# A change to a kernel

A Trainium2 kernel in Tile for eight cores. Each change is traced through the code before it is run; then its result is given, and at the end why.

## The inputs

From the reference program:

~~~python
D_MODEL = 2048
BATCH = 1
SEQ = 256
DEPTH = 1
CHUNK = 64
HG_HEADS = 8
HG_DK = 128
HG_DV = 128
HG_WIDTH = HG_HEADS * HG_DV
AT_HEADS = 16
AT_DH = 64
AT_WIDTH = AT_HEADS * AT_DH
LEFT_CHUNKS = 8
BAND = (LEFT_CHUNKS + 1) * CHUNK
REL_CLIP = 256
N_REL = 2 * REL_CLIP + 1
D_FF = 4 * D_MODEL
N_BRANCH = 2
EPS = 1e-6
D_IN = 4 * HG_WIDTH + 3 * AT_WIDTH + N_BRANCH * D_MODEL
SPLIT_POINTS = (HG_WIDTH, 2 * HG_WIDTH, 3 * HG_WIDTH, 4 * HG_WIDTH,
                4 * HG_WIDTH + AT_WIDTH, 4 * HG_WIDTH + 2 * AT_WIDTH, 4 * HG_WIDTH + 3 * AT_WIDTH)
kernel_name = "hybrid_hgrn2_chunkattn_gated_block"
_drawn_inputs = setup_float32
def setup_float32(seed: int = 0) -> dict:
    key = jax.random.key(0)
    ks = jax.random.split(key, 13)
    f32 = jnp.float32
    x = jax.random.normal(ks[0], (BATCH, SEQ, D_MODEL), f32)
    w_in = jax.random.normal(ks[1], (DEPTH, D_MODEL, D_IN), f32) * D_MODEL ** -0.5
    lb_logits = jax.random.normal(ks[2], (DEPTH + 1, HG_WIDTH), f32)
    hg_norm_w = 1.0 + 0.02 * jax.random.normal(ks[3], (DEPTH, HG_DV), f32)
    rel_bias = 0.1 * jax.random.normal(ks[4], (DEPTH, AT_HEADS, N_REL), f32)
    w_branch_a = jax.random.normal(ks[5], (DEPTH, HG_WIDTH, D_MODEL), f32) * HG_WIDTH ** -0.5
    w_branch_b = jax.random.normal(ks[6], (DEPTH, AT_WIDTH, D_MODEL), f32) * AT_WIDTH ** -0.5
    w_out = jax.random.normal(ks[7], (DEPTH, D_MODEL, D_MODEL), f32) * D_MODEL ** -0.5
    norm_mix_w = 1.0 + 0.02 * jax.random.normal(ks[8], (DEPTH, D_MODEL), f32)
    norm_mlp_w = 1.0 + 0.02 * jax.random.normal(ks[9], (DEPTH, D_MODEL), f32)
    w_up = jax.random.normal(ks[10], (DEPTH, D_MODEL, D_FF), f32) * D_MODEL ** -0.5
    w_down = jax.random.normal(ks[11], (DEPTH, D_FF, D_MODEL), f32) * D_FF ** -0.5
    norm_final_w = 1.0 + 0.02 * jax.random.normal(ks[12], (D_MODEL,), f32)
    return {"x": x, "w_in": w_in, "lb_logits": lb_logits, "hg_norm_w": hg_norm_w,
            "rel_bias": rel_bias, "w_branch_a": w_branch_a, "w_branch_b": w_branch_b,
            "w_out": w_out, "norm_mix_w": norm_mix_w, "norm_mlp_w": norm_mlp_w,
            "w_up": w_up, "w_down": w_down, "norm_final_w": norm_final_w}
def setup_float32(seed=0):
    import zlib
    import numpy as np
    out = dict(_drawn_inputs(seed))
    spreads = {}
    factors = {'hg_norm_w': 21.624,
     'rel_bias': 44.645,
     'norm_mix_w': 5.431,
     'norm_mlp_w': 14.59,
     'norm_final_w': 24.835}
    for name, (base, spread) in spreads.items():
        noise = np.random.default_rng([zlib.crc32(name.encode()), seed]).standard_normal(out[name].shape)
        drawn = base * np.exp(spread * noise) if base else spread * noise
        out[name] = __import__('jax').numpy.asarray(drawn.astype(out[name].dtype))
    for name, factor in factors.items():
        out[name] = (out[name] * factor).astype(out[name].dtype)
    return out
def setup_inputs():
    return {k: jnp.asarray(v).astype(jnp.bfloat16) for k, v in setup_float32(0).items()}
~~~

## The kernel

This version passes the check below. Parts that the changes do not touch are left out, as marked.

~~~python
import numpy as np
import concourse.bass as bass
import concourse.tile as tile
from concourse import mybir
AX8 = ("core_a", "core_b", "hbm")
BF = mybir.dt.bfloat16
F32 = mybir.dt.float32
ACT = mybir.ActivationFunctionType
ALU = mybir.AluOpType
AXX = mybir.AxisListType.X
EPS = 1e-6
NEG = -1.0e30
# ... lines 13 to 20 left out
def level_masks():
    s = np.arange(128)[:, None] % 32
    t = np.arange(32)[None, :]
    out = [(s == t)]
    for m in (1, 2, 4, 8, 16):
        x = s ^ t
        out.append((x >= m) & (x < 2 * m) & (t > s))
    return np.stack(out, axis=1).astype(np.float32)
def attn_mask():
    t = np.arange(128)[:, None]
    s = np.arange(128)[None, :]
    return np.where((t < 64) & (s >= 64), NEG, 0.0).astype(np.float32)
def kernel(tc: tile.TileContext, ins: dict, outs: list) -> None:
    nc = tc.nc
    pid = nc.partition_id()
    G = [list(range(8))]
# ... lines 37 to 43 stand in the diff
    def load(out, in_, lag=3):
        d = nc.sync.dma_start(out=out, in_=in_)
        if lag and len(dmas) >= lag:
            tc.add_manual_dep(
                d.ins,
                dmas[-lag].ins.name,
                mybir.DependencyInfo(mybir.DependencyClass.Sync, mybir.DependencyReason.DATA),
                reason="throttle",
            )
        dmas.append(d)
        return d
    import contextlib
    early = contextlib.ExitStack()
# ... lines 57 to 73 stand in the diff
        wo = W.tile([128, 16, 256], BF, name="wo")
# ... lines 75 to 97 stand in the diff
                out=R[:, j, :],
                in_=bass.AP(rb, hp * 2052 + j * 513 + 129, [[1, 128], [1, 256]]),
            )
        for j in range(2):
            for kk in range(2):
                load(wg[j][:, kk * 8:(kk + 1) * 8, :], win_r[:, kk * 8:(kk + 1) * 8, bass.ds(pid * 256 + 7168 + 2048 * j, 256)])
        load(wab[0][:], ins["w_branch_a"][0].rearrange("(k p) n -> p k n", p=128))
        load(wab[1][:], ins["w_branch_b"][0].rearrange("(k p) n -> p k n", p=128))
        wor = ins["w_out"][0].rearrange("(k p) n -> p k n", p=128)
        for kk in range(2):
            load(wo[:, kk * 8:(kk + 1) * 8, :], wor[:, kk * 8:(kk + 1) * 8, :])
        nc.sync.dma_start(
            out=wfin[:],
            in_=ins["norm_final_w"].rearrange("(c s f) -> c s f", s=8, f=64)[:, bass.ds(pid, 1), :]
            .rearrange("c s f -> (s c) f").partition_broadcast(128) if False else
            bass.AP(ins["norm_final_w"], pid * 64, [[0, 128], [512, 4], [1, 64]]),
# ... lines 114 to 131 stand in the diff
                s = cc.sems[sem_i[0]]
                sem_i[0] += 1
                if a2a:
                    inc = cc.remote_dma_broadcast_einops(dst, src, remote_sem=s, rearrange="R p S f -> S p R f")
# ... lines 136 to 147 stand in the diff
                    for t in range(2):
                        nc.tensor.transpose(
                            pt[:, i, t * 128:(t + 1) * 128],
# ... lines 151 to 167 stand in the diff
            nc.vector.tensor_scalar(out=ms[:], in0=ss[:], scalar1=1.0 / 2048, scalar2=EPS, op0=ALU.mult, op1=ALU.add)
            rstd = C.tile([128, 2], F32, name="rstd")
            nc.gpsimd.tensor_tensor(rstd[:], ms[:], nhalf[:, 0:2], ALU.pow)
# ... lines 171 to 190 stand in the diff
                    for k in range(16):
                        nc.tensor.matmul(ps[:, h, :], lhsT=w[:, k, h * 128:(h + 1) * 128], rhs=xT[:, k, :], start=(k == 0), stop=(k == 15))
                return ps
            def proj_tok(w):
                ps = PS.tile([128, 2, 256], F32, name="ps", tag="mm")
                for t in range(2):
                    for k in range(16):
# ... lines 198 to 209 stand in the diff
                for t in range(2):
                    nc.scalar.activation(v[:, t, :], ps[:, t, :], ACT.Copy, scale=rstd[:, t:t + 1])
                return v
            with tc.If(pid < 4) as cond:
# ... lines 214 to 324 stand in the diff
                    sg = T.tile([128, 2, 256], F32, name="sg")
# ... lines 326 to 342 stand in the diff
                    for ab in range(2):
                        sl = slice(64 * ab, 64 * ab + 64)
                        nc.vector.scalar_tensor_tensor(out=qz[sl, ab, :, :], in0=ps[sl, :, :], scalar=0.125, in1=bc(rbc[sl, :, :], [64, 2, 256]), op0=ALU.mult, op1=ALU.mult)
                    v = value(T)
                    pT = T.tile([128, 4, 3, 128], BF, name="pT")
                    for hh in range(4):
                        pair, ab = hh // 2, hh % 2
                        s_ = PS.tile([128, 384], F32, name="s_", tag="sc")
                        nc.tensor.matmul(s_[:, 0:128], lhsT=qz[:, ab, pair, 0:128], rhs=kT[:, pair, 0:128], start=True, stop=False)
                        nc.tensor.matmul(s_[:, 0:128], lhsT=R[:, hh, 0:128], rhs=anti, start=False, stop=False)
                        nc.tensor.matmul(s_[:, 0:128], lhsT=ident, rhs=amask, start=False, stop=True)
                        nc.tensor.matmul(s_[:, 128:384], lhsT=qz[:, ab, pair, 128:256], rhs=kT[:, pair, :], start=True, stop=False)
                        nc.tensor.matmul(s_[:, 128:256], lhsT=R[:, hh, 128:256], rhs=anti, start=False, stop=False)
                        nc.tensor.matmul(s_[:, 256:384], lhsT=R[:, hh, 0:128], rhs=anti, start=False, stop=False)
                        nc.tensor.matmul(s_[:, 256:384], lhsT=ident, rhs=amask, start=False, stop=True)
# ... lines 358 to 360 left out
                        for t, sl in enumerate((slice(0, 128), slice(128, 384))):
                            nc.vector.tensor_reduce(nm[:, t:t + 1], s_[:, sl], AXX, ALU.max, negate=True)
                            nc.scalar.activation(p[:, sl], s_[:, sl], ACT.Exp, bias=nm[:, t:t + 1], accum_out=sm[:, t:t + 1])
                        ri = T.tile([128, 2], F32, name=f"ri{hh}")
                        nc.vector.reciprocal(ri[:], sm[:])
                        for t, sl in enumerate((slice(0, 128), slice(128, 384))):
                            nc.vector.tensor_scalar(out=p[:, sl], in0=p[:, sl], scalar1=ri[:, t:t + 1], scalar2=None, op0=ALU.mult)
                        pp = PS.tile([128, 3, 128], BF, name="pp", tag="sc")
                        for i in range(3):
                            nc.tensor.transpose(pp[:, i, :], p[:, i * 128:(i + 1) * 128], ident)
                        nc.scalar.activation(pT[:, hh, :, :], pp[:], ACT.Copy)
                    po = PS.tile([128, 2, 256], F32, name="po", tag="sc")
                    for hh in range(4):
                        pair, ab = hh // 2, hh % 2
                        sl = slice(64 * ab, 64 * ab + 64)
                        c0 = 64 * hh
                        nc.tensor.matmul(po[sl, pair, :], lhsT=v[:, 0, c0:c0 + 64], rhs=pT[:, hh, 0:2, :].rearrange("p a b -> p (a b)"), start=True, stop=False)
# ... lines 378 to 393 stand in the diff
                    for j in range(2):
                        for k in range(8):
# ... lines 396 to 407 stand in the diff
                for j in range(2):
                    jc = slice(j * 128, (j + 1) * 128)
                    for k in range(16):
                        nc.tensor.matmul(ps[:, j, :], lhsT=wo[:, k, jc], rhs=mAll[t][:, k // 2, k % 2, :], start=(k == 0), stop=False)
                    nc.tensor.matmul(ps[:, j, :], lhsT=xs[:, t, jc], rhs=ident, start=False, stop=True)
                hsend = C.tile([128, 2, 128], BF, name=f"hsend{t}")
                nc.vector.tensor_copy(hsend[:], ps[:])
                hsq = C.tile([128, 2, 128], BF, name=f"hsq{t}")
                nc.scalar.activation(hsq[:], ps[:], ACT.Square)
                exchange(hAll[t][:].rearrange("p r a b -> p r (a b)"), hsend[:].rearrange("p a b -> p (a b)"))
                pq = PS.tile([128, 1], F32, name="pq", tag="sc")
                for j in range(2):
                    nc.tensor.matmul(pq[:], lhsT=hsq[:, j, :], rhs=onesb[:], start=(j == 0), stop=(j == 1))
                sqs = C.tile([128, 2], F32, name=f"sqs{t}")
                nc.vector.memset(sqs[:], 0.0)
                nc.vector.tensor_copy(sqs[:, 0:1], pq[:])
                exchange(sAll[t][:], sqs[:])
            for t in range(2):
                st = C.tile([128, 1], F32, name=f"st{t}")
                nc.vector.tensor_reduce(st[:], sAll[t][:].rearrange("p r a -> p (r a)"), AXX, ALU.add)
# ... lines 428 to 439 stand in the diff
                    nc.vector.tensor_scalar(out=wu[c][:, k, :], in0=wu[c][:, k, :], scalar1=wmf[:, k:k + 1], scalar2=None, op0=ALU.mult)
                for t in range(2):
                    ps = PS.tile([128, 2, 128], F32, name="pu", tag="mm")
# ... lines 443 to 495 stand in the diff
~~~

## The check

Each version is built for the chip and then run in the instruction-level simulator with its race detector on. The run must end, and the outputs must be finite and agree with the reference within bounds. A version can fail by a data race, a semaphore race, a deadlock, NaN or inf, wrong values, a read of memory that it has not written, or a refusal by the build. The simulator fills memory that was never written with NaN and refuses most reads of bytes that still belong to an earlier tile. Tile gives a tile its slot at its first write; tiles of one tag take their slots in the order in which the code first writes them, while other ready work may be reordered; a deadlock over slots is found when the kernel is built. The race detector takes semaphore waits and drains, with what follows from them, as order. Queue order serves between TensorE's matmuls and transposes, except in the row-tile case below; on another engine it does not order a compute instruction's write after an earlier compute instruction's read, whatever the distance. It also counts as data races, when nothing orders them, two engines on one PSUM bank and 32-partition quadrant, reads included; two matmuls from different row tiles of one tiling mode into one bank and quadrant; and two Pool instructions in which different Q7 cores both read or both write the same 16 partitions, the cores being counted from each operand's start partition. A wait on an engine's compute instruction covers its earlier compute instructions. Most reads of SBUF or PSUM bytes last written under another tensor's name are refused, padding included.

## Change 1, to the kernel above

~~~diff
--- before.py
+++ after.py
@@ -37,7 +37,7 @@
     def bc(ap, shape):
         return ap.broadcast_to(shape)
     consts_np = np.concatenate(
-        [np.eye(128), np.eye(128)[::-1], attn_mask(), level_masks().reshape(128, 192)], axis=1
+        [np.eye(128)[::-1], attn_mask(), level_masks().reshape(128, 192)], axis=1
     ).astype(np.float32)
     ctab = nc.inline_tensor(consts_np, name="ctab")
     dmas = []
@@ -57,17 +57,20 @@
     with tc.sbuf_pool(name="W", bufs=1) as W, tc.sbuf_pool(name="C", bufs=1) as C, \
             tc.psum_pool(name="PS", bufs=4) as PS:
         E = early.enter_context(tc.sbuf_pool(name="E", bufs=1))
-        rows = C.tile([23, 128], BF, name="rows")
+        rows = C.tile([16, 128], BF, name="rows")
         x = E.tile([128, 2, 2048], BF, name="x")
-        cst = C.tile([128, 576], BF, name="cst")
+        cst = C.tile([128, 448], BF, name="cst")
+        identb = C.tile([128, 128], BF, name="identb")
+        warm = C.tile([128, 256], BF, name="warm")
+        rows2 = C.tile([21, 128], BF, name="rows2")
         identf = C.tile([128, 128], F32, name="identf")
         onesf = C.tile([128, 128], F32, name="onesf")
         onesb = C.tile([128, 1], BF, name="onesb")
         nhalf = C.tile([128, 4], F32, name="nhalf")
-        ident = cst[:, 0:128]
-        anti = cst[:, 128:256]
-        amask = cst[:, 256:384]
-        lmask = cst[:, 384:576].rearrange("p (l t) -> p l t", l=6)
+        ident = identb[:]
+        anti = cst[:, 0:128]
+        amask = cst[:, 128:256]
+        lmask = cst[:, 256:448].rearrange("p (l t) -> p l t", l=6)
         pcs = [E.tile([128, 16, 256], BF, name=f"pc{j}") for j in range(4)]
         wg = [E.tile([128, 16, 256], BF, name=f"wg{j}") for j in range(2)]
         wab = [W.tile([128, 8, 256], BF, name=f"wab{j}") for j in range(2)]
@@ -75,23 +78,31 @@
         wu = [W.tile([128, 16, 256], BF, name=f"wu{j}") for j in range(4)]
         R = C.tile([128, 4, 256], BF, name="R")
         wfin = C.tile([128, 4, 64], BF, name="wfin")
+        nc.vector.memset(warm[:], 0.0)
+        nc.gpsimd.memset(identb[:], 0.0)
+        nc.gpsimd.affine_select(out=identb[:], in_=identb[:], compare_op=ALU.not_equal, fill=1.0, base=0, pattern=[[-1, 128]], channel_multiplier=1)
+        nc.vector.memset(onesf[:], 1.0)
+        nc.vector.memset(onesb[:], 1.0)
+        nc.vector.memset(nhalf[:], -0.5)
+        epst = C.tile([128, 1], F32, name="epst")
+        nc.vector.memset(epst[:], EPS)
         w_in = ins["w_in"][0]
         load(rows[0:16, :], ins["norm_mix_w"][0].rearrange("(k p) -> k p", p=128), 0)
-        nc.gpsimd.dma_start(out=cst[:], in_=ctab[:, :])
         xr = ins["x"][0].rearrange("(t p) d -> p t d", p=128)
         for c in range(4):
             load(x[:, :, c * 512:(c + 1) * 512], xr[:, :, c * 512:(c + 1) * 512], 0)
         hp = pid % 4
         grp = pid // 4
-        nc.sync.dma_start(out=rows[16:18, :], in_=ins["norm_mlp_w"][0, bass.ds(pid * 256, 256)].rearrange("(k p) -> k p", p=128))
-        nc.sync.dma_start(out=rows[18:19, :], in_=ins["hg_norm_w"][:, :])
-        nc.sync.dma_start(out=rows[19:21, :], in_=ins["lb_logits"][0, bass.ds(hp * 256, 256)].rearrange("(k p) -> k p", p=128))
-        nc.sync.dma_start(out=rows[21:23, :], in_=ins["lb_logits"][1, bass.ds(hp * 256, 256)].rearrange("(k p) -> k p", p=128))
+        nc.sync.dma_start(out=rows2[0:16, :], in_=ins["norm_mlp_w"][0].rearrange("(k p) -> k p", p=128))
+        nc.sync.dma_start(out=rows2[16:17, :], in_=ins["hg_norm_w"][:, :])
+        nc.sync.dma_start(out=rows2[17:19, :], in_=ins["lb_logits"][0, bass.ds(hp * 256, 256)].rearrange("(k p) -> k p", p=128))
+        nc.sync.dma_start(out=rows2[19:21, :], in_=ins["lb_logits"][1, bass.ds(hp * 256, 256)].rearrange("(k p) -> k p", p=128))
         base = grp * 4096 + hp * 256
         win_r = w_in.rearrange("(k p) n -> p k n", p=128)
         for j, o in enumerate((1024, 0, 2048, 3072)):
             for kk in range(2):
                 load(pcs[j][:, kk * 8:(kk + 1) * 8, :], win_r[:, kk * 8:(kk + 1) * 8, bass.ds(base + o, 256)])
+        nc.gpsimd.dma_start(out=cst[:], in_=ctab[:, :])
         rb = ins["rel_bias"]
         for j in range(4):
             nc.sync.dma_start(
@@ -114,18 +125,15 @@
         )
         wur = ins["w_up"][0].rearrange("(k p) n -> p k n", p=128)
         for j in range(4):
-            for kk in range(2):
-                load(wu[j][:, kk * 8:(kk + 1) * 8, :], wur[:, kk * 8:(kk + 1) * 8, j * 256:(j + 1) * 256])
-        nc.vector.memset(onesf[:], 1.0)
-        nc.vector.memset(onesb[:], 1.0)
-        nc.vector.memset(nhalf[:], -0.5)
+            for kk in range(4):
+                load(wu[j][:, kk * 4:(kk + 1) * 4, :], wur[:, kk * 4:(kk + 1) * 4, j * 256:(j + 1) * 256])
         yAll = [C.tile([128, 8, 2, 128], BF, name=f"yAll{t}") for t in range(2)]
         mAll = [C.tile([128, 8, 2, 128], BF, name=f"mAll{t}") for t in range(2)]
         hAll = [C.tile([128, 8, 2, 128], BF, name=f"hAll{t}") for t in range(2)]
         sAll = [C.tile([128, 8, 2], F32, name=f"sAll{t}") for t in range(2)]
         rAll = [[C.tile([128, 8, 64], BF, name=f"rAll{t}_{c}") for c in range(4)] for t in range(2)]
-        gAll = [[C.tile([128, 8, 33], F32, name=f"gAll{t}_{c}") for c in range(4)] for t in range(2)]
-        shared = [a[:] for a in yAll + mAll + hAll + sAll + rAll[0] + rAll[1] + gAll[0] + gAll[1]]
+        gAll = [C.tile([128, 4, 8, 33], F32, name=f"gAll{t}") for t in range(2)]
+        shared = [a[:] for a in yAll + mAll + hAll + sAll + rAll[0] + rAll[1] + gAll]
         with tc.collective(replica_groups=G, shared_outs=shared, sems=24) as cc:
             sem_i = [0]
             def exchange(dst, src, a2a=False):
@@ -136,12 +144,15 @@
                 else:
                     inc = cc.remote_dma_broadcast_einops(dst, src, remote_sem=s, repeat="R p f -> S p R f")
                 cc.wait_inc(s, inc, acquire=[dst])
-            nc.vector.tensor_copy(identf[:], ident)
-            vecs = C.tile([128, 23], F32, name="vecs")
+            pw = PS.tile([128, 256], F32, name="pw", tag="sc")
+            for i in range(16):
+                nc.tensor.matmul(pw[:], lhsT=warm[:, 0:128], rhs=warm[:], start=True, stop=True)
+            vecs = C.tile([128, 16], F32, name="vecs")
             pv_ = PS.tile([128, 16], BF, name="pv_", tag="sc")
-            nc.tensor.transpose(pv_[:], rows[0:16, :], ident[0:16, 0:16])
-            nc.vector.tensor_copy(vecs[:, 0:16], pv_[:])
+            nc.tensor.transpose(pv_[:], rows[:], ident[0:16, 0:16])
+            nc.vector.tensor_copy(vecs[:], pv_[:])
             xT = E.tile([128, 16, 256], BF, name="xT")
+            lastv = lasta = None
             for c in range(4):
                 pt = PS.tile([128, 4, 256], BF, name="pt", tag="mm")
                 for i in range(4):
@@ -151,17 +162,19 @@
                             x[:, t, (c * 4 + i) * 128:(c * 4 + i + 1) * 128], ident)
                 for i in range(4):
                     d = c * 4 + i
-                    if i % 2 == 0:
-                        nc.vector.tensor_scalar(out=xT[:, d, :], in0=pt[:, i, :], scalar1=vecs[:, d:d + 1], scalar2=None, op0=ALU.mult)
+                    if i == 3 or (i == 1 and c % 2 == 0):
+                        lasta = nc.scalar.activation(xT[:, d, :], pt[:, i, :], ACT.Copy, scale=vecs[:, d:d + 1])
                     else:
-                        nc.scalar.activation(xT[:, d, :], pt[:, i, :], ACT.Copy, scale=vecs[:, d:d + 1])
+                        lastv = nc.vector.tensor_scalar(out=xT[:, d, :], in0=pt[:, i, :], scalar1=vecs[:, d:d + 1], scalar2=None, op0=ALU.mult)
             ss4 = C.tile([128, 2, 4], F32, name="ss4")
-            for c in range(4):
-                cs = slice(c * 512, (c + 1) * 512)
-                jk0 = E.tile([128, 512], BF, name="jk0")
-                jk1 = E.tile([128, 512], BF, name="jk1")
-                nc.scalar.activation(jk0[:], x[:, 0, cs], ACT.Square, accum_out=ss4[:, 0, c:c + 1])
-                nc.vector.scalar_tensor_tensor(out=jk1[:], in0=x[:, 1, cs], scalar=1.0, in1=x[:, 1, cs], op0=ALU.mult, op1=ALU.mult, accum_out=ss4[:, 1, c:c + 1])
+            with tc.issue_after(lasta.ins), tc.issue_after(lastv.ins):
+                for c in range(4):
+                    cs = slice(c * 512, (c + 1) * 512)
+                    jk0 = E.tile([128, 512], BF, name="jk0")
+                    jk1 = E.tile([128, 512], BF, name="jk1")
+                    nc.scalar.activation(jk0[:], x[:, 0, cs], ACT.Square, accum_out=ss4[:, 0, c:c + 1])
+                    nc.vector.scalar_tensor_tensor(out=jk1[:], in0=x[:, 1, cs], scalar=1.0, in1=x[:, 1, cs], op0=ALU.mult, op1=ALU.mult, accum_out=ss4[:, 1, c:c + 1])
+                nc.vector.tensor_copy(identf[:], ident)
             ss = C.tile([128, 2], F32, name="ss")
             nc.vector.tensor_reduce(ss[:], ss4[:], AXX, ALU.add)
             ms = C.tile([128, 2], F32, name="ms")
@@ -171,20 +184,21 @@
             dg = C.tile([128, 2, 128], F32, name="dg")
             for t in range(2):
                 nc.vector.tensor_scalar(out=dg[:, t, :], in0=identf[:], scalar1=rstd[:, t:t + 1], scalar2=None, op0=ALU.mult)
-            pr = PS.tile([128, 256], F32, name="pr", tag="sc")
-            nc.tensor.matmul(pr[:], lhsT=onesf[:], rhs=dg[:].rearrange("p a b -> p (a b)"), start=True, stop=True)
             rbc = C.tile([128, 1, 256], F32, name="rbc")
-            nc.scalar.activation(rbc[:, 0, :], pr[:], ACT.Copy)
-            pv2 = PS.tile([128, 24], BF, name="pv2", tag="sc")
-            nc.tensor.transpose(pv2[:, 0:23], rows[:], ident[0:23, 0:23])
-            vec2 = C.tile([128, 7], F32, name="vec2")
-            nc.vector.tensor_copy(vec2[:], pv2[:, 16:23])
-            wml = vec2[:, 0:2]
-            hgw = vec2[:, 2:3]
+            vec2 = C.tile([128, 21], F32, name="vec2")
+            wmf = vec2[:, 0:16]
+            hgw = vec2[:, 16:17]
+            def bcast_stats():
+                pr = PS.tile([128, 256], F32, name="pr", tag="sc")
+                nc.tensor.matmul(pr[:], lhsT=onesf[:], rhs=dg[:].rearrange("p a b -> p (a b)"), start=True, stop=True)
+                nc.scalar.activation(rbc[:, 0, :], pr[:], ACT.Copy)
+                pv2 = PS.tile([128, 22], BF, name="pv2", tag="sc")
+                nc.tensor.transpose(pv2[:, 0:21], rows2[:], ident[0:21, 0:21])
+                nc.vector.tensor_copy(vec2[:], pv2[:, 0:21])
             xs = C.tile([128, 2, 256], BF, name="xs")
             nc.gpsimd.tensor_copy(xs[:], x[:, :, bass.ds(pid * 256, 256)])
             ysend = [C.tile([128, 2, 128], BF, name=f"ysend{t}") for t in range(2)]
-            gate = [C.tile([128, 2, 256], BF, name=f"gate{j}") for j in range(2)]
+            gate = [C.tile([128, 2, 2, 128], BF, name=f"gate{t}") for t in range(2)]
             def proj_T(w):
                 ps = PS.tile([128, 2, 256], F32, name="ps", tag="mm")
                 for h in range(2):
@@ -198,12 +212,16 @@
                         nc.tensor.matmul(ps[:, t, :], lhsT=xT[:, k, t * 128:(t + 1) * 128], rhs=w[:, k, :], start=(k == 0), stop=(k == 15))
                 return ps
             rb2 = bc(rbc[:], [128, 2, 256])
-            def gates(T):
+            def gates(t):
+                tsl = slice(t * 128, (t + 1) * 128)
+                ps = PS.tile([128, 2, 2, 128], F32, name="pg", tag="mm")
                 for j in range(2):
-                    ps = proj_T(wg[j])
-                    z = T.tile([128, 2, 256], F32, name=f"zgate{j}")
-                    nc.vector.tensor_tensor(z[:], ps[:], rb2, ALU.mult)
-                    nc.scalar.activation(gate[j][:], z[:], ACT.Sigmoid)
+                    for h in range(2):
+                        for k in range(16):
+                            nc.tensor.matmul(ps[:, j, h, :], lhsT=wg[j][:, k, h * 128:(h + 1) * 128], rhs=xT[:, k, tsl], start=(k == 0), stop=(k == 15))
+                z = C.tile([128, 4, 128], F32, name=f"zgate{t}")
+                nc.vector.tensor_tensor(z[:], ps[:].rearrange("p j h t -> p (j h) t"), bc(rbc[:, :, tsl], [128, 4, 128]), ALU.mult)
+                nc.scalar.activation(gate[t][:].rearrange("p j h t -> p (j h) t"), z[:], ACT.Sigmoid)
             def value(T):
                 ps = proj_tok(pcs[2])
                 v = T.tile([128, 2, 256], BF, name="v")
@@ -214,111 +232,102 @@
                 with tc.sbuf_pool(name="H", bufs=1) as T:
                     S = T.tile([128, 2, 3, 128], BF, name="S")
                     nc.gpsimd.memset(S[:], 0.0)
+                    ps = proj_T(pcs[0])
+                    bcast_stats()
                     lb = T.tile([128, 2], F32, name="lb")
                     oml = T.tile([128, 2], F32, name="oml")
                     dl = T.tile([128, 2], F32, name="dl")
-                    nc.vector.tensor_tensor(dl[:], vec2[:, 3:5], vec2[:, 5:7], ALU.subtract)
+                    nc.vector.tensor_tensor(dl[:], vec2[:, 17:19], vec2[:, 19:21], ALU.subtract)
                     nc.scalar.activation(lb[:], dl[:], ACT.Sigmoid)
                     nc.scalar.activation(oml[:], dl[:], ACT.Sigmoid, scale=-1.0)
-                    ps = proj_T(pcs[0])
                     zf = T.tile([128, 2, 256], F32, name="zf")
                     nc.vector.tensor_tensor(zf[:], ps[:], rb2, ALU.mult)
                     f = T.tile([128, 2, 256], F32, name="f")
                     nc.scalar.activation(f[:], zf[:], ACT.Sigmoid)
                     g = T.tile([128, 2, 256], F32, name="g")
+                    QK0 = T.tile([128, 2, 2, 256], BF, name="QK0")
+                    QKh = [T.tile([128, 2, 256], BF, name=f"QKh{h}") for h in range(2)]
                     for h in range(2):
                         nc.vector.tensor_scalar(out=g[:, h, :], in0=f[:, h, :], scalar1=oml[:, h:h + 1], scalar2=lb[:, h:h + 1], op0=ALU.mult, op1=ALU.add)
-                    K = T.tile([128, 2, 256], BF, name="K")
-                    nc.vector.tensor_scalar(out=K[:], in0=g[:], scalar1=-1.0, scalar2=1.0, op0=ALU.mult, op1=ALU.add)
+                        nc.vector.tensor_scalar(out=QKh[h][:, 1, :], in0=g[:, h, :], scalar1=-1.0, scalar2=1.0, op0=ALU.mult, op1=ALU.add)
+                    tots = [g]
+                    for m in (1, 2, 4, 8, 16, 32):
+                        tv = tots[-1][:].rearrange("p h (n two) -> p (h n) two", two=2)
+                        tot2 = T.tile([128, 2, 128 // m], F32, name=f"tot{m}")
+                        nc.vector.tensor_tensor(tot2[:].rearrange("p h n -> p (h n)"), tv[:, :, 0], tv[:, :, 1], ALU.mult)
+                        tots.append(tot2)
                     ps = proj_T(pcs[1])
                     zq = T.tile([128, 2, 256], F32, name="zq")
                     nc.vector.tensor_tensor(zq[:], ps[:], rb2, ALU.mult)
                     sq = T.tile([128, 2, 256], F32, name="sq")
                     nc.scalar.activation(sq[:], zq[:], ACT.Sigmoid)
                     Q0 = T.tile([128, 2, 256], BF, name="Q0")
-                    nc.vector.scalar_tensor_tensor(out=Q0[:], in0=zq[:], scalar=128.0 ** -0.5, in1=sq[:], op0=ALU.mult, op1=ALU.mult)
-                    Q = T.tile([128, 2, 256], BF, name="Q")
-                    nc.vector.tensor_tensor(Q[:], Q0[:], g[:], ALU.mult)
                     scs = [PS.tile([128, 6, 2, 32], F32, name=f"scs{h}", tag="sc") for h in range(2)]
-                    def small(lv, Qx):
+                    scm = PS.tile([128, 2, 2, 32], F32, name="scm", tag="sc")
+                    scb = PS.tile([128, 512], F32, name="scb", tag="sc")
+                    v64 = scb[0:64, 256:512].rearrange("p (h a t) -> p h a t", h=2, a=2)
+                    v128 = scb[:, 0:256].rearrange("p (h t) -> p h t", h=2)
+                    red = T.tile([128, 2, 2, 32], BF, name="red")
+                    def small(h, lv, Kx, Qx):
+                        for b in range(8):
+                            hf, j = b // 4, b % 4
+                            nc.tensor.matmul(
+                                scs[h][32 * j:32 * j + 32, lv, hf, :],
+                                lhsT=Kx[:, 32 * b:32 * b + 32], rhs=Qx[:, 32 * b:32 * b + 32],
+                                start=True, stop=True)
+                    def update(h, m):
+                        n = 128 // m
+                        q_ = QKh[h][:]
+                        qk = bass.AP(q_.tensor, q_.offset + m, [list(q_.ap[0]), [256 - m, 2], [2 * m, n], [1, m]])
+                        lv = {1: 0, 2: 1, 4: 2, 8: 3, 16: 4, 32: 5, 64: 6}[m]
+                        t_ = tots[lv][:, h, :].rearrange("p (n two) -> p two n", two=2).unsqueeze(3)
+                        nc.vector.tensor_tensor(qk, qk, bc(t_, [128, 2, n, m]), ALU.mult)
+                    for h in range(2):
+                        nc.vector.scalar_tensor_tensor(out=Q0[:, h, :], in0=zq[:, h, :], scalar=128.0 ** -0.5, in1=sq[:, h, :], op0=ALU.mult, op1=ALU.mult)
+                        nc.vector.tensor_tensor(QKh[h][:, 0, :], Q0[:, h, :], g[:, h, :], ALU.mult)
+                    for h in range(2):
+                        small(h, 0, QKh[h][:, 1, :], Q0[:, h, :])
+                    lv = 1
+                    for m in (1, 2, 4, 8, 16, 32, 64, 128):
                         for h in range(2):
-                            for b in range(8):
-                                hf, j = b // 4, b % 4
-                                nc.tensor.matmul(
-                                    scs[h][32 * j:32 * j + 32, lv, hf, :],
-                                    lhsT=K[:, h, 32 * b:32 * b + 32], rhs=Qx[:, h, 32 * b:32 * b + 32],
-                                    start=True, stop=True)
-                    small(0, Q0)
-                    tot = g
-                    m = 1
-                    lv = 1
-                    scb = None
-                    while m <= 128:
-                        if m <= 16:
-                            small(lv, Q)
-                            lv += 1
-                        elif m == 32:
-                            scm = PS.tile([128, 2, 2, 32], F32, name="scm", tag="sc")
-                            for h in range(2):
+                            Kx, Qx = QKh[h][:, 1, :], QKh[h][:, 0, :]
+                            if m <= 16:
+                                small(h, lv, Kx, Qx)
+                            elif m == 32:
                                 for hf in range(2):
                                     for jj in range(2):
                                         s0 = hf * 128 + 64 * jj
-                                        nc.tensor.matmul(scm[64 * jj:64 * jj + 32, h, hf, :], lhsT=K[:, h, s0:s0 + 32], rhs=Q[:, h, s0 + 32:s0 + 64], start=True, stop=True)
+                                        nc.tensor.matmul(scm[64 * jj:64 * jj + 32, h, hf, :], lhsT=Kx[:, s0:s0 + 32], rhs=Qx[:, s0 + 32:s0 + 64], start=True, stop=True)
+                            elif m == 64:
+                                for hf in range(2):
+                                    s0 = hf * 128
+                                    nc.tensor.matmul(v64[:, h, hf, :], lhsT=Kx[:, s0:s0 + 64], rhs=Qx[:, s0 + 64:s0 + 128], start=True, stop=True)
+                            else:
+                                nc.tensor.matmul(v128[:, h, :], lhsT=Kx[:, 0:128], rhs=Qx[:, 128:256], start=True, stop=True)
+                            if m < 128:
+                                update(h, m)
+                        lv += 1
+                        if m == 32:
                             for jj in range(2):
                                 nc.scalar.activation(S[64 * jj:64 * jj + 32, :, 0::2, 64 * jj + 32:64 * jj + 64], scm[64 * jj:64 * jj + 32, :, :, :], ACT.Copy)
                         elif m == 64:
-                            scb = PS.tile([128, 512], F32, name="scb", tag="sc")
-                            v64 = scb[0:64, 256:512].rearrange("p (h a t) -> p h a t", h=2, a=2)
+                            nc.scalar.activation(S[0:64, :, 0::2, 64:128], v64, ACT.Copy)
+                        elif m == 128:
+                            nc.scalar.activation(S[:, :, 1, :], v128, ACT.Copy)
+                        if m == 16:
                             for h in range(2):
+                                mk = T.tile([128, 6, 2, 32], F32, name=f"mk{h}")
                                 for hf in range(2):
-                                    s0 = hf * 128
-                                    nc.tensor.matmul(v64[:, h, hf, :], lhsT=K[:, h, s0:s0 + 64], rhs=Q[:, h, s0 + 64:s0 + 128], start=True, stop=True)
-                            nc.scalar.activation(S[0:64, :, 0::2, 64:128], v64, ACT.Copy)
-                        else:
-                            v128 = scb[:, 0:256].rearrange("p (h t) -> p h t", h=2)
-                            for h in range(2):
-                                nc.tensor.matmul(v128[:, h, :], lhsT=K[:, h, 0:128], rhs=Q[:, h, 128:256], start=True, stop=True)
-                            nc.scalar.activation(S[:, :, 1, :], v128, ACT.Copy)
-                        if m < 128:
-                            n = 256 // (2 * m)
-                            Qv = Q[:].rearrange("p h (n two m) -> p (h n) two m", two=2, m=m)
-                            Kv = K[:].rearrange("p h (n two m) -> p (h n) two m", two=2, m=m)
-                            tv = tot[:].rearrange("p h (n two) -> p (h n) two", two=2)
-                            nc.vector.tensor_tensor(Qv[:, :, 1, :], Qv[:, :, 1, :], bc(tv[:, :, 0:1], [128, 2 * n, m]), ALU.mult)
-                            nc.vector.tensor_tensor(Kv[:, :, 0, :], Kv[:, :, 0, :], bc(tv[:, :, 1:2], [128, 2 * n, m]), ALU.mult)
-                            if m < 64:
-                                tot2 = T.tile([128, 2, n], F32, name=f"tot{m}")
-                                nc.vector.tensor_tensor(tot2[:].rearrange("p h n -> p (h n)"), tv[:, :, 0], tv[:, :, 1], ALU.mult)
-                                tot = tot2
-                            if m == 16:
-                                red = T.tile([128, 2, 2, 32], BF, name="red")
-                                for h in range(2):
-                                    mk = T.tile([128, 6, 2, 32], F32, name=f"mk{h}")
-                                    for hf in range(2):
-                                        nc.vector.tensor_tensor(mk[:, :, hf, :], scs[h][:, :, hf, :], lmask, ALU.mult)
-                                    with nc.allow_low_precision("bf16 scores"):
-                                        nc.vector.tensor_reduce(red[:, h, :, :], mk[:].rearrange("p l a t -> p a t l"), AXX, ALU.add)
-                                for j in range(4):
-                                    nc.gpsimd.tensor_copy(S[32 * j:32 * j + 32, :, 0::2, 32 * j:32 * j + 32], red[32 * j:32 * j + 32, :, :, :])
-                        m *= 2
+                                    nc.vector.tensor_tensor(mk[:, :, hf, :], scs[h][:, :, hf, :], lmask, ALU.mult)
+                                with nc.allow_low_precision("bf16 scores"):
+                                    nc.vector.tensor_reduce(red[:, h, :, :], mk[:].rearrange("p l a t -> p a t l"), AXX, ALU.add)
+                            for j in range(4):
+                                o_, i_ = S[32 * j:32 * j + 32, :, 0::2, 32 * j:32 * j + 32], red[32 * j:32 * j + 32, :, :, :]
+                                if j % 2 == 0:
+                                    nc.gpsimd.tensor_copy(o_, i_)
+                                else:
+                                    nc.scalar.activation(o_, i_, ACT.Copy)
                     v = value(T)
-                    po = PS.tile([128, 2, 2, 128], F32, name="po", tag="sc")
-                    for h in range(2):
-                        c0 = h * 128
-                        nc.tensor.matmul(po[:, 0, h, :], lhsT=S[:, h, 0, :], rhs=v[:, 0, c0:c0 + 128], start=True, stop=True)
-                        nc.tensor.matmul(po[:, 1, h, :], lhsT=S[:, h, 1, :], rhs=v[:, 0, c0:c0 + 128], start=True, stop=False)
-                        nc.tensor.matmul(po[:, 1, h, :], lhsT=S[:, h, 2, :], rhs=v[:, 1, c0:c0 + 128], start=False, stop=True)
-                    osq = T.tile([128, 4, 128], F32, name="osq")
-                    pof = po[:].rearrange("p a h d -> p (a h) d")
-                    nc.scalar.activation(osq[:], pof, ACT.Square)
-                    os_ = T.tile([128, 4], F32, name="os_")
-                    nc.vector.tensor_reduce(os_[:], osq[:], AXX, ALU.add)
-                    om = T.tile([128, 4], F32, name="om")
-                    nc.vector.tensor_scalar(out=om[:], in0=os_[:], scalar1=1.0 / 128, scalar2=EPS, op0=ALU.mult, op1=ALU.add)
-                    orr = T.tile([128, 4], F32, name="orr")
-                    nc.gpsimd.tensor_tensor(orr[:], om[:], nhalf[:], ALU.pow)
-                    ob = T.tile([128, 4, 128], BF, name="ob")
-                    nc.vector.tensor_tensor(ob[:], pof, bc(orr[:].unsqueeze(2), [128, 4, 128]), ALU.mult)
                     ps = proj_T(pcs[3])
                     zg = T.tile([128, 2, 256], F32, name="zg")
                     nc.vector.tensor_tensor(zg[:], ps[:], rb2, ALU.mult)
@@ -326,17 +335,35 @@
                     nc.scalar.activation(sg[:], zg[:], ACT.Sigmoid)
                     shg = T.tile([128, 2, 256], F32, name="shg")
                     nc.vector.scalar_tensor_tensor(out=shg[:], in0=zg[:], scalar=hgw, in1=sg[:], op0=ALU.mult, op1=ALU.mult)
-                    pT = PS.tile([128, 4, 128], BF, name="pT", tag="sc")
-                    for i in range(4):
-                        nc.tensor.transpose(pT[:, i, :], ob[:, i, :], ident)
                     for t in range(2):
-                        nc.vector.tensor_tensor(ysend[t][:], pT[:, 2 * t:2 * t + 2, :], shg[:, :, t * 128:(t + 1) * 128], ALU.mult)
-                    gates(T)
+                        po = PS.tile([128, 2, 128], F32, name="po", tag="sc")
+                        for h in range(2):
+                            c0 = h * 128
+                            if t == 0:
+                                nc.tensor.matmul(po[:, h, :], lhsT=S[:, h, 0, :], rhs=v[:, 0, c0:c0 + 128], start=True, stop=True)
+                            else:
+                                nc.tensor.matmul(po[:, h, :], lhsT=S[:, h, 1, :], rhs=v[:, 0, c0:c0 + 128], start=True, stop=False)
+                                nc.tensor.matmul(po[:, h, :], lhsT=S[:, h, 2, :], rhs=v[:, 1, c0:c0 + 128], start=False, stop=True)
+                        osq = T.tile([128, 2, 128], F32, name=f"osq{t}")
+                        nc.scalar.activation(osq[:], po[:], ACT.Square)
+                        os_ = T.tile([128, 2], F32, name=f"os_{t}")
+                        nc.vector.tensor_reduce(os_[:], osq[:], AXX, ALU.add)
+                        om = T.tile([128, 2], F32, name=f"om{t}")
+                        nc.vector.tensor_scalar(out=om[:], in0=os_[:], scalar1=1.0 / 128, scalar2=EPS, op0=ALU.mult, op1=ALU.add)
+                        orr = T.tile([128, 2], F32, name=f"orr{t}")
+                        nc.gpsimd.tensor_tensor(orr[:], om[:], nhalf[:, 0:2], ALU.pow)
+                        ob = T.tile([128, 2, 128], BF, name=f"ob{t}")
+                        nc.vector.tensor_tensor(ob[:], po[:], bc(orr[:].unsqueeze(2), [128, 2, 128]), ALU.mult)
+                        pT = PS.tile([128, 2, 128], BF, name="pT", tag="sc")
+                        for i in range(2):
+                            nc.tensor.transpose(pT[:, i, :], ob[:, i, :], ident)
+                        nc.vector.tensor_tensor(ysend[t][:], pT[:], shg[:, :, t * 128:(t + 1) * 128], ALU.mult)
             with cond.Else():
                 with tc.sbuf_pool(name="A", bufs=1) as T:
                     qz = T.tile([128, 2, 2, 256], BF, name="qz")
                     nc.gpsimd.memset(qz[:], 0.0)
                     ps = proj_T(pcs[0])
+                    bcast_stats()
                     kT = T.tile([128, 2, 256], BF, name="kT")
                     nc.vector.tensor_tensor(kT[:], ps[:], rb2, ALU.mult)
                     ps = proj_T(pcs[1])
@@ -378,16 +405,9 @@
                         nc.tensor.matmul(po[sl, pair, 128:256], lhsT=v[:, 1, c0:c0 + 64], rhs=pT[:, hh, 2, :], start=False, stop=True)
                     for t in range(2):
                         nc.vector.tensor_copy(ysend[t][:], po[:, :, t * 128:(t + 1) * 128])
-                    gates(T)
-            early.close()
-            L = early.enter_context(tc.sbuf_pool(name="L", bufs=1, reuse_waits="tile"))
-            wd = [L.tile([128, 8, 512], BF, name=f"wd{j}") for j in range(4)]
-            wdr = ins["w_down"][0].rearrange("(k p) n -> p k n", p=128)
-            for j in range(4):
-                for kk in range(2):
-                    load(wd[j][:, kk * 4:(kk + 1) * 4, :], wdr[:, kk * 4:(kk + 1) * 4, j * 512:(j + 1) * 512])
             for t in range(2):
                 exchange(yAll[t][:].rearrange("p r a b -> p r (a b)"), ysend[t][:].rearrange("p a b -> p (a b)"))
+            gates(0)
             for t in range(2):
                 ps = PS.tile([128, 2, 2, 128], F32, name="pm", tag="mm")
                 for ab in range(2):
@@ -396,12 +416,20 @@
                             nc.tensor.matmul(ps[:, ab, j, :], lhsT=wab[ab][:, k, j * 128:(j + 1) * 128], rhs=yAll[t][:, 4 * ab + k // 2, k % 2, :], start=(k == 0), stop=(k == 7))
                 ma = C.tile([128, 2, 128], BF, name=f"ma{t}")
                 mb = C.tile([128, 2, 128], BF, name=f"mb{t}")
-                tsl = slice(t * 128, (t + 1) * 128)
-                nc.vector.tensor_tensor(ma[:], ps[:, 0], gate[0][:, :, tsl], ALU.mult)
-                nc.vector.tensor_tensor(mb[:], ps[:, 1], gate[1][:, :, tsl], ALU.mult)
+                nc.vector.tensor_tensor(ma[:], ps[:, 0], gate[t][:, 0], ALU.mult)
+                nc.vector.tensor_tensor(mb[:], ps[:, 1], gate[t][:, 1], ALU.mult)
                 msend = C.tile([128, 2, 128], BF, name=f"msend{t}")
                 nc.vector.tensor_tensor(msend[:], ma[:], mb[:], ALU.add)
                 exchange(mAll[t][:].rearrange("p r a b -> p r (a b)"), msend[:].rearrange("p a b -> p (a b)"))
+                if t == 0:
+                    gates(1)
+            early.close()
+            L = early.enter_context(tc.sbuf_pool(name="L", bufs=1, reuse_waits="tile"))
+            wd = [L.tile([128, 8, 512], BF, name=f"wd{j}") for j in range(4)]
+            wdr = ins["w_down"][0].rearrange("(k p) n -> p k n", p=128)
+            for j in range(4):
+                for kk in range(4):
+                    load(wd[j][:, kk * 2:(kk + 1) * 2, :], wdr[:, kk * 2:(kk + 1) * 2, j * 512:(j + 1) * 512])
             r2 = C.tile([128, 2], F32, name="r2")
             for t in range(2):
                 ps = PS.tile([128, 2, 128], F32, name="ph", tag="mm")
@@ -428,12 +456,6 @@
                 sm_ = C.tile([128, 1], F32, name=f"sm_{t}")
                 nc.vector.tensor_scalar(out=sm_[:], in0=st[:], scalar1=1.0 / 2048, scalar2=EPS, op0=ALU.mult, op1=ALU.add)
                 nc.vector.reciprocal(r2[:, t:t + 1], sm_[:])
-            rowm = C.tile([16, 128], BF, name="rowm")
-            nc.sync.dma_start(out=rowm[:], in_=ins["norm_mlp_w"][0].rearrange("(k p) -> k p", p=128))
-            pvm = PS.tile([128, 16], BF, name="pvm", tag="sc")
-            nc.tensor.transpose(pvm[:], rowm[:], ident[0:16, 0:16])
-            wmf = C.tile([128, 16], F32, name="wmf")
-            nc.vector.tensor_copy(wmf[:], pvm[:])
             aT = L.tile([128, 8, 256], BF, name="aT")
             for c in range(4):
                 for k in range(16):
@@ -443,53 +465,58 @@
                     for mm in range(2):
                         for k in range(16):
                             nc.tensor.matmul(ps[:, mm, :], lhsT=wu[c][:, k, mm * 128:(mm + 1) * 128], rhs=hAll[t][:, k // 2, k % 2, :], start=(k == 0), stop=(k == 15))
-                    rl = L.tile([128, 2, 128], F32, name=f"rl{c}_{t}")
-                    nc.scalar.activation(rl[:], ps[:], ACT.Relu)
-                    nc.vector.tensor_tensor(aT[:, 2 * c:2 * c + 2, t * 128:(t + 1) * 128], rl[:], rl[:], ALU.mult)
+                    nc.vector.scalar_tensor_tensor(out=aT[:, 2 * c:2 * c + 2, t * 128:(t + 1) * 128], in0=ps[:], scalar=0.0, in1=ps[:], op0=ALU.max, op1=ALU.mult)
             hres = [L.tile([128, 4, 128], BF, name=f"hres{t}") for t in range(2)]
             for t in range(2):
                 hv = hAll[t][:].rearrange("p (c q) a b -> p c (q a b)", q=2)
                 nc.gpsimd.tensor_copy(hres[t][:], hv[:, :, bass.ds((pid // 2) * 128, 128)])
             sel = C.tile([128, 64], BF, name="sel")
-            nc.gpsimd.tensor_copy(sel[:], cst[:, bass.ds((pid % 2) * 64, 64)])
+            nc.gpsimd.tensor_copy(sel[:], identb[:, bass.ds((pid % 2) * 64, 64)])
             psend = [[L.tile([128, 8, 64], BF, name=f"psend{t}_{c}") for c in range(4)] for t in range(2)]
             gsend = [[L.tile([128, 33], F32, name=f"gsend{t}_{c}") for c in range(4)] for t in range(2)]
-            for c in range(4):
-                for t in range(2):
-                    ps = PS.tile([128, 512], F32, name="pd", tag="mm")
-                    for k in range(8):
-                        nc.tensor.matmul(ps[:], lhsT=aT[:, k, t * 128:(t + 1) * 128], rhs=wd[c][:, k, :], start=(k == 0), stop=(k == 7))
-                    pf = psend[t][c][:].rearrange("p s f -> p (s f)")
-                    if t == 0:
-                        nc.scalar.activation(pf, ps[:], ACT.Copy, scale=r2[:, t:t + 1])
-                    else:
-                        nc.vector.tensor_scalar(out=pf, in0=ps[:], scalar1=r2[:, t:t + 1], scalar2=None, op0=ALU.mult)
-                    exchange(rAll[t][c][:], psend[t][c][:], a2a=True)
-                    pf2 = PS.tile([128, 64], F32, name="pf2", tag="sc")
-                    for r in range(8):
-                        nc.tensor.matmul(pf2[:], lhsT=ident, rhs=rAll[t][c][:, r, :], start=(r == 0), stop=False)
-                    nc.tensor.matmul(pf2[:], lhsT=hres[t][:, c, :], rhs=sel[:], start=False, stop=True)
-                    jk = L.tile([128, 64], F32, name=f"jk{t}_{c}")
-                    nc.scalar.activation(jk[:], pf2[:], ACT.Square, accum_out=gsend[t][c][:, 32:33])
-                    nc.vector.tensor_tensor(gsend[t][c][:, 0:32].bitcast(BF), pf2[:], wfin[:, c, :], ALU.mult)
-                    exchange(gAll[t][c][:], gsend[t][c][:])
+            def down(c, t):
+                ps = PS.tile([128, 512], F32, name="pd", tag="mm")
+                for k in range(8):
+                    nc.tensor.matmul(ps[:], lhsT=aT[:, k, t * 128:(t + 1) * 128], rhs=wd[c][:, k, :], start=(k == 0), stop=(k == 7))
+                pf = psend[t][c][:].rearrange("p s f -> p (s f)")
+                if t == 0:
+                    nc.scalar.activation(pf, ps[:], ACT.Copy, scale=r2[:, t:t + 1])
+                else:
+                    nc.vector.tensor_scalar(out=pf, in0=ps[:], scalar1=r2[:, t:t + 1], scalar2=None, op0=ALU.mult)
+                exchange(rAll[t][c][:], psend[t][c][:], a2a=True)
+            def fin(c, t):
+                pf2 = PS.tile([128, 64], F32, name="pf2", tag="sc")
+                nc.tensor.matmul(pf2[:], lhsT=hres[t][:, c, :], rhs=sel[:], start=True, stop=False)
+                for r in range(8):
+                    nc.tensor.matmul(pf2[:], lhsT=ident, rhs=rAll[t][c][:, r, :], start=False, stop=(r == 7))
+                jk = L.tile([128, 64], F32, name=f"jk{t}_{c}")
+                nc.scalar.activation(jk[:], pf2[:], ACT.Square, accum_out=gsend[t][c][:, 32:33])
+                nc.vector.tensor_tensor(gsend[t][c][:, 0:32].bitcast(BF), pf2[:], wfin[:, c, :], ALU.mult)
+                exchange(gAll[t][:, c], gsend[t][c][:])
+            blocks = [(c, t) for c in range(4) for t in range(2)]
+            with tc.manual_schedule(engines={mybir.EngineType.PE, mybir.EngineType.Pool}):
+                for i in range(10):
+                    if i < 8:
+                        down(*blocks[i])
+                    if i >= 2:
+                        fin(*blocks[i - 2])
             outt = L.tile([128, 2, 2048], BF, name="outt")
             outr = outs[0][0].rearrange("(t p) d -> p t d", p=128)
             for t in range(2):
-                sp = C.tile([128, 4], F32, name=f"sp{t}")
-                for c in range(4):
-                    nc.vector.tensor_reduce(sp[:, c:c + 1], gAll[t][c][:, :, 32:33].rearrange("p r a -> p (r a)"), AXX, ALU.add)
                 sf = C.tile([128, 1], F32, name=f"sf{t}")
-                nc.vector.tensor_reduce(sf[:], sp[:], AXX, ALU.add)
+                nc.vector.tensor_reduce(sf[:], gAll[t][:, :, :, 32], mybir.AxisListType.XY, ALU.add)
                 sn = C.tile([128, 1], F32, name=f"sn{t}")
-                nc.vector.tensor_scalar(out=sn[:], in0=sf[:], scalar1=1.0 / 2048, scalar2=EPS, op0=ALU.mult, op1=ALU.add)
+                nc.scalar.activation(sn[:], sf[:], ACT.Sqrt, scale=1.0 / 2048, bias=epst[:])
                 rf = C.tile([128, 1], F32, name=f"rf{t}")
-                nc.gpsimd.tensor_tensor(rf[:], sn[:], nhalf[:, 0:1], ALU.pow)
+                nc.vector.reciprocal(rf[:], sn[:])
                 for c in range(4):
                     o = outt[:, t, c * 512:(c + 1) * 512].rearrange("p (s f) -> p s f", s=8)
-                    if c % 2 == 0:
-                        nc.vector.tensor_scalar(out=o, in0=gAll[t][c][:, :, 0:32].bitcast(BF), scalar1=rf[:], scalar2=None, op0=ALU.mult)
+                    i_ = gAll[t][:, c, :, 0:32].bitcast(BF)
+                    if c != 1:
+                        nc.vector.tensor_scalar(out=o, in0=i_, scalar1=rf[:], scalar2=None, op0=ALU.mult)
                     else:
-                        nc.scalar.activation(o, gAll[t][c][:, :, 0:32].bitcast(BF), ACT.Copy, scale=rf[:])
-                nc.sync.dma_start(out=outr[:, t, :], in_=outt[:, t, :])
+                        nc.scalar.activation(o, i_, ACT.Copy, scale=rf[:])
+                    if c % 2 == 1:
+                        cs = slice((c - 1) * 512, (c + 1) * 512)
+                        nc.sync.dma_start(out=outr[:, t, cs], in_=outt[:, t, cs])
         early.close()
~~~

### Trace

1. Hunks in order.
   - `consts_np` loses the first identity: 448 columns.
   - `rows` becomes [16,128]. `rows2` [21,128], `identb`, `warm` and `epst` are new. `ident` points to `identb`, and the `cst` views shift by 128.
   - Memsets move up, and the `cst` DMA moves after the `pcs` loads. `wu` loads are cut in four.
   - `gAll` becomes two tiles [128,4,8,33].
   - A warm-up PSUM tile `pw` (tag `sc`) is added. The ACT/DVE split of `xT` changes, and `issue_after` wraps the square sums.
   - `bcast_stats()` moves into both branches and fills `rbc` and `vec2` [128,21].
   - `gates(t)` is per token half and follows the If.
   - The HGRN branch uses `QKh[h]`, a precomputed `tots` list and a hand-built access pattern. Its output is per `t`.
   - `early.close()` and the `wd` loads move after the merge loop.
   - `rowm`/`wmf` go. The ReLU-square becomes one VectorE instruction.
   - Down and final stages are software-pipelined under `manual_schedule`. The last norm uses Sqrt and reciprocal.

2. Identity. `nc.gpsimd.memset(identb[:], 0.0)` is followed by `affine_select` with `channel_multiplier=1` and `pattern=[[-1, 128]]`. The tested value is p − j. Where it is nonzero the 0 stays, and where p = j the fill 1.0 lands. Both Pool instructions start at partition 0, so each Q7 core meets its own 16 partitions. `cst` is 128+128+192 = 448 columns, matching 0:128, 128:256 and 256:448.

3. Is every row of `rows2` written? The DMAs cover 0:16, 16:17, 17:19 and 19:21, which is 21 rows. The transpose writes 21 bf16 elements. The Trainium skill's PSUM page says 2-byte transposes write in pairs, so the odd last one also zeroes column 21, and `pv2` has 22 columns. `vec2` takes 0:21. `wmf` is 0:16, `hgw` 16, and the `dl` operands 17:19 and 19:21. Both branches call `bcast_stats()`, so `rbc` and `vec2` are written whichever branch runs, before `gates` and the `wu` scaling.

4. `pw` is written 16 times by TensorE and never read; queue order serves there. First writes of tag `sc` run `pw`, `pv_`, `pr`, `pv2`, then `scs0`, `scs1`, `scm`, `scb`: four slots and then four again. The copies to `vecs`, `rbc` and `vec2` free `pv_`, `pr` and `pv2`. `po` for t=0 needs `scs0` back, which the `mk` products release at m=16. No later tile is needed for that, so no slot cycle appears.

5. `issue_after`: the last `lasta` is c=3, i=3 and the last `lastv` is c=3, i=2. Neither reads `ss4`, `jk0`, `jk1` or `identf`, so the extra edges point one way.

6. Does `update` hit the right elements?
   - The pattern is offset m, dims [256−m,2], [2m,n], [1,m]. For m=1, n=128, the first half touches Q at 1,3,…,255. The second starts at 1+255 = 256, which is K at 0,2,…,254.
   - For m=16, n=8, Q starts at 16 with step 32 and K at 256.
   - For m=64, n=2, Q is 64..127 and 192..255; K is 0..63 and 128..191.
   - `t_` gives the left total to Q and the right to K. `tots` sizes per head are 256,128,64,32,16,8,4, and `lv` 6 gives 4 = 2n.
   - The pattern stays inside the 512-element row, which the SBUF page's warning on row overruns requires.

7. Level bookkeeping: level 0 uses `Q0` and unscaled K. m=1..16 use `lv` 1..5, so `scs` has all six levels before `mk`. v64 and v128 share `scb`'s bank, but every matmul there is a closed single group, and `first_mm` clears bits, not data. `S` blocks at j=1,3 go to ScalarE from SBUF `red`, a legal operand. `QK0` is never written or read.

8. Space, largest case in the H branch.
   - W: 8192+8192+32768 = 49152.
   - E: 8192+32768+16384+8192+2048 = 67584.
   - C: 5856 for constants, 41344 for shared buffers, about 16192 for the rest, giving 63392.
   - H: 30720, or 32768 if the dead `QK0` counts.
   - Sum: 210848, or 212896, against about 208 KiB. It fits either way, by 96 bytes in the worse count. L is about 58.6 kB, below the closed E.

9. `gates(t)`: `pg` is 2×2×128×4 = 2048 bytes, one bank. Its four groups run one after another, each closed at k=15. `wg` and `xT` live in E, and `early.close()` now follows `gates(1)`, so both are alive when read. Shapes [128,4,128] agree with the broadcast of `rbc[:, :, tsl]`.

10. ReLU-square. The old pair was `nc.scalar.activation(rl[:], ps[:], ACT.Relu)` and a VectorE product of two SBUF reads. The new line is `nc.vector.scalar_tensor_tensor(... in0=ps[:], scalar=0.0, in1=ps[:], op0=ALU.max, op1=ALU.mult)`. `ps` is `PS.tile([128, 2, 128], F32, name="pu", tag="mm")`, so both tensor inputs are in PSUM. Is that legal? The PSUM page says a VectorE instruction may take at most one tensor input from PSUM. Given two, the chip reads the second as zeros without an error. Its exceptions are pointer scalars and the match-load pairs; `in1` is a full [128,2,128] tensor and is neither. All 8 executions (c 0..3, t 0..1) have this form. If the rule is checked, the build refuses. If the zeros are modelled, max(ps,0)·0 makes `aT` zero and the MLP branch vanishes, leaving finite wrong outputs.

11. Other new VectorE lines for the same rule: `ob` takes PSUM `po` and SBUF `orr`. `ysend` takes PSUM `pT` and SBUF `shg`. `ma` takes PSUM `ps` and SBUF `gate`. Each has one PSUM tensor, as have `z`, `mb`, `mk` and the `gsend` product, so the fault is confined to step 10.

12. Pipeline: i=0,1 run only `down`; i=2 runs down(2,…) then fin of block 0; i=8,9 run only `fin`. Every core follows the same order, and each `fin` waits for an exchange issued two trips earlier. Semaphores used are 2+2+2+2+8+8 = 24, equal to `sems=24`. `pf2` opens with `start=True` on the `hres` product and closes at r==7.

13. Tail: `gAll[t][:, :, :, 32]` is [128,4,8] and reduces over XY to one value. Sqrt(sum/2048 + EPS) followed by reciprocal equals the old power −0.5. `epst` is memset early. Output halves are sent after c=1 and c=3, once both blocks are filled.

14. Weighing: the layouts, slots, semaphore count and space close. The one fault stands on every schedule: two PSUM tensor inputs to one VectorE instruction. It would be met at the build if the operand rule is enforced there, else as wrong values in the MLP branch. The printed lines do not show which, and a simulator blind to the rule would let the version pass. Refusal is ranked first because the build comes before any value.

Verdict before the run: the build refuses it (chance of passing: 32 in 100).

### Result

The version was refused by the build.

~~~text
AssertionError: scalar_tensor_tensor: in0 and in1 cannot both be in PSUM; an instruction reads at most one non-scalar input from PSUM (copy one to SBUF first)
~~~

## Trying a fix

Step 10 found this fault. The message names `scalar_tensor_tensor` with `in0` and `in1` both in PSUM, which are the two uses of the `pu` tile `ps`. A repair needs one of them in SBUF; step 11 clears the other new VectorE lines.

~~~diff
--- before.py
+++ after.py
@@ -466,5 +466,7 @@
                         for k in range(16):
                             nc.tensor.matmul(ps[:, mm, :], lhsT=wu[c][:, k, mm * 128:(mm + 1) * 128], rhs=hAll[t][:, k // 2, k % 2, :], start=(k == 0), stop=(k == 15))
-                    nc.vector.scalar_tensor_tensor(out=aT[:, 2 * c:2 * c + 2, t * 128:(t + 1) * 128], in0=ps[:], scalar=0.0, in1=ps[:], op0=ALU.max, op1=ALU.mult)
+                    rl = L.tile([128, 2, 128], F32, name=f"rl{c}_{t}")
+                    nc.scalar.activation(rl[:], ps[:], ACT.Copy)
+                    nc.vector.scalar_tensor_tensor(out=aT[:, 2 * c:2 * c + 2, t * 128:(t + 1) * 128], in0=ps[:], scalar=0.0, in1=rl[:], op0=ALU.max, op1=ALU.mult)
             hres = [L.tile([128, 4, 128], BF, name=f"hres{t}") for t in range(2)]
             for t in range(2):
~~~

The product max(ps, 0) times the fp32 copy `rl` is still the squared ReLU, with one PSUM tensor operand. The read of `rl` orders ScalarE's read of the bank before VectorE's. Eight `rl` tiles add 8192 bytes to pool L, about 66.8 kB, still below the closed E. The risk lies in what the refusal hid: the H branch is within 96 bytes of the limit, and the unread `pw`, the unwritten `QK0` and the hand-built pattern are untested. Chance of passing: 77 in 100.

The patched version was refused by the build.

~~~text
ValueError: Not enough space for pool "H" with 32 kb per partition, max_allocated=0 in MemoryType.SB. There was 31.9375 kb per partition left
Pool allocated at kernel.py:232
~~~

### A second try, on top of the first

The first fault is gone: the operand refusal no longer shows, and the one that now shows lay hidden behind it. Pool `H` needs 32 kb, 32768 bytes per partition, and 31.9375 kb, 32704 bytes, are left: 64 bytes short. Step 8 reached the same 32768 with `QK0` counted, but expected 96 bytes to spare; so about 160 bytes beneath `H` are missing from its sum, likely in left-out lines or in what the build reserves. The `rl` tiles play no part, since `L` opens after `H` is gone. The change's line for `QK0`, 2×2×256 bf16 or 2048 bytes, set it off: the tile is neither written nor read, as `QKh` took its work, yet the pool reserves it. A repair has to free 64 bytes; dropping this dead tile frees 2048 and touches no value.

~~~diff
--- before.py
+++ after.py
@@ -246,5 +246,4 @@
                     nc.scalar.activation(f[:], zf[:], ACT.Sigmoid)
                     g = T.tile([128, 2, 256], F32, name="g")
-                    QK0 = T.tile([128, 2, 2, 256], BF, name="QK0")
                     QKh = [T.tile([128, 2, 256], BF, name=f"QKh{h}") for h in range(2)]
                     for h in range(2):
~~~

Without `QK0`, pool `H` needs 30720 bytes against 32704 left, so it fits with 1984 to spare. No instruction named the tile, so nothing else changes. Pool `L`, with `rl` about 66.8 kB, takes the room of the closed E. What remains open is whatever the two refusals hid: scheduling of the down and final stages under `manual_schedule`, the hand-built pattern in `update`, and the never-read `pw`. Chance of passing: 80 in 100.

The patched version passed the check.

The run confirms both mends: the change builds and passes with one PSUM input per VectorE instruction and without `QK0`; the patched version was not run on a chip. The patch cures both faults and gives up the one-instruction ReLU-square. The first forecast's "within 96 bytes of the limit" is false: `H` was 64 bytes over. The 160 uncounted bytes are placed by a guess at left-out lines or at what the build reserves, which the run does not settle.

## Why change 1 failed

A VectorE instruction may take at most one tensor input from PSUM. The Trainium skill's PSUM page gives the rule, and the builder asserts it at the call. One tile given twice counts twice, while the immediate `scalar=0.0` does not count. Before the change, `rl` came from `ACT.Relu` on ScalarE and VectorE multiplied two SBUF reads, so the rule was met.

The second fault is one of space. A pool takes its room per partition for the tiles declared in it, and a tile that nothing writes or reads counts as well. The sum has to fit what the pools already open leave free, reserved bytes and left-out tiles included. Before the change, `H` held no `QK0`, and `identb`, `warm` and `rows2` did not lie beneath it.

The trace in hindsight. The verdict was right. Step 10 decided it, and its open doubt, whether the builder enforces the limit or zeros would be modelled, is settled by the message. Step 11 found one PSUM tensor each in `ob`, `ysend` and `ma`, which the patched version bears out, since it keeps those lines.

Step 8's "It fits either way, by 96 bytes in the worse count" is false. `QK0` counts, and with it `H` was 64 bytes too large. The sizes recounted from the printed tiles, each padded to 32 bytes per partition, give step 8's sums, but 160 bytes lie outside them. So step 14's "The one fault" and its claim that the space closes are false too. Steps 7 and 8 rightly called `QK0` dead.

Step 12 gives the call at i=2 as `down(2,…)`, but `blocks[2]` is (1, 0), so the call is `down(1, 0)`. The verdict does not rest on it.

To carry over. When instructions, on whatever engines, are fused into one VectorE instruction that reads a matmul result, count the tensor inputs that lie in PSUM: the same PSUM tile given as `in0` and `in1` counts twice and is refused. A space sum that closes by less than its uncounted tiles does not close, and a dead tile belongs in it.
